# A change to a kernel

A Trainium2 kernel in Tile. Each change is traced through the code before it is run; then its result is given, and at the end why.

## The inputs

From the reference program:

~~~python
D_MODEL = 1024
BATCH = 1
SEQ = 256
DEPTH = 1
HEAD_DIM = 64
MIX_WIDTH = D_MODEL
ATTN_HEADS = 6
ATTN_KV_HEADS = 2
ATTN_GROUP = ATTN_HEADS // ATTN_KV_HEADS
ATTN_WIDTH = ATTN_HEADS * HEAD_DIM
ATTN_KV_WIDTH = ATTN_KV_HEADS * HEAD_DIM
WINDOW = 128
BLOCK_Q = 128
N_BUCKETS = 32
MAX_EXACT = N_BUCKETS // 2
MAX_DISTANCE = WINDOW
RWKV_HEADS = 6
RWKV_HEAD_DIM = 64
RWKV_WIDTH = RWKV_HEADS * RWKV_HEAD_DIM
D_DECAY_LORA = 32
D_AAA_LORA = 32
D_MV_LORA = 16
D_GATE_LORA = 64
RWKV_SHIFT_COLS = 3 * RWKV_WIDTH + D_DECAY_LORA + D_AAA_LORA + D_GATE_LORA
MEM_TOKENS = 256
MEM_HEADS = 4
MEM_WIDTH = MIX_WIDTH - ATTN_WIDTH - RWKV_WIDTH
IN_BASE = ATTN_WIDTH + 2 * ATTN_KV_WIDTH + RWKV_SHIFT_COLS + MEM_WIDTH
D_FF = 2816
CONV_WIDTH = 3
EPS = 1e-6
GN_EPS = 64e-5
L2_EPS = 1e-12
MOBA_HEADS = 8
MOBA_HEAD_DIM = 64
MOBA_BLOCK = 256
MOBA_TOPK = 3
MOBA_Q_CHUNK = 64
DIFF_HEADS = 4
DIFF_HEAD_DIM = 64
ATTN_Q_BLOCK = 128
ROPE_THETA = 10000.0
N_GROUPS = 4
EXPERT_TOPK = 2
def setup_inputs(seed=0):
    out = dict(first_inputs(seed))
    for name, value in second_inputs(seed + 1).items():
        if name != "x":
            out[name + "_2"] = value
    return out
def setup_inputs(seed=0):
    import zlib
    import numpy as np
    out = dict(_drawn_inputs(seed))
    spreads = {}
    factors = {'attn_q_norm': 3.748,
     'attn_k_norm': 3.945,
     'attn_sinks': 8.0,
     'rwkv_w2': 2.744,
     'rwkv_k_k': 3.917,
     'rwkv_ln_b': 7.286,
     'mem_norm_g': 5.857,
     'mem_q_norm': 8.0,
     'mem_k_norm': 8.0,
     'conv_b': 3.394,
     'b_ada_2': 3.362,
     'norm1_g_2': 8.0,
     'lambda_q1_2': 8.0,
     'lambda_k1_2': 8.0,
     'lambda_q2_2': 3.106,
     'lambda_k2_2': 7.409,
     'diff_subln_g_2': 8.0,
     'norm2_g_2': 7.447,
     'b_group_2': 8.0,
     'b_expert_2': 22.271,
     'final_g_2': 8.266}
    for name, (base, spread) in spreads.items():
        noise = np.random.default_rng([zlib.crc32(name.encode()), seed]).standard_normal(out[name].shape)
        drawn = base * np.exp(spread * noise) if base else spread * noise
        out[name] = jnp.asarray(drawn.astype(out[name].dtype))
    for name, factor in factors.items():
        out[name] = (out[name] * factor).astype(out[name].dtype)
    return out
~~~

## The kernel

This version passes the check below. Parts that the changes do not touch are left out, as marked.

~~~python
import math
from contextlib import ExitStack
import numpy as np
import concourse.bass as bass
import concourse.tile as tile
from concourse import mybir
F32 = mybir.dt.float32
F32R = mybir.dt.float32r
BF = mybir.dt.bfloat16
I32 = mybir.dt.int32
U32 = mybir.dt.uint32
AF = mybir.ActivationFunctionType
OP = mybir.AluOpType
AX = mybir.AxisListType
PS = bass.MemoryType.PSUM
T = 256
D = 1024
NE = 32
CAP = 32
EG = 4
OC = 64
NMORE = 9
NRAW = 6
# ... lines 24 to 31 stand in the diff
SEQ = "PMMMPMMMPMMDGMMDGDDGDDDBGBD"
SQ = 1
E4 = 3
EA = 1
E1 = ()
E2 = 0
E3 = 1
FB = 22
LAM_INIT = 0.8 - 0.6 * math.exp(-0.3 * 0)
HEADS = [0, 2, 4, 1, 3, 5]
def _layout(parts):
    at, n = {}, 0
    for name, w in parts:
        at[name] = (n, n + w)
        n += w
    return at, n
MPAR, NMPAR = _layout([("relb", 6), ("w2", 384), ("lw", 384)])
PAR, NPAR = _layout([
    ("mix_g", 8), ("mem_g", 8), ("ffn_g", 8), ("n1_g", 8), ("mu", 10), ("a0", 3), ("k_k", 3), ("k_a", 3),
    ("r_k", 3), ("ln_w", 3), ("ln_b", 3), ("subln", 1), ("gq", 1), ("gk", 1), ("mgq", 1), ("mgk", 1),
    ("c", 8), ("sinks", 6), ("b_rt", 40), ("conv_b", 44), ("conv_w", 132), ("lam", 256),
])
MCST, NMCST = _layout([("tri", 256), ("gmask", 512), ("lev", 384), ("sel", 2), ("hot", 383)])
# ... lines 55 to 59 left out
def consts_of_shapes():
    a, am = np.zeros((128, NCST), np.float32), np.zeros((128, NMCST), np.float32)
    def put(name, v):
        z, (lo, hi) = (a, CST[name]) if name in CST else (am, MCST[name])
        v = np.asarray(v, np.float32)
        z[:v.shape[0], lo:hi] = v.reshape(v.shape[0], hi - lo)
# ... lines 66 to 110 left out
def pack_params(p):
    a, am = np.zeros((128, NPAR), np.float32), np.zeros((128, NMPAR), np.float32)
    def put(name, v, rows=128):
        z, (lo, hi) = (a, PAR[name]) if name in PAR else (am, MPAR[name])
        z[:rows, lo:hi] = np.asarray(v).reshape(rows, hi - lo)
    def cols(v):
        return np.asarray(v).reshape(-1, 128).T
    put("mix_g", cols(p["mix_norm_g"]))
    put("mem_g", cols(p["mem_norm_g"]))
    put("ffn_g", cols(p["ffn_norm_g"]))
    put("n1_g", cols(p["norm1_g_2"]))
    put("mu", cols(p["rwkv_mu"]))
    put("a0", cols(p["rwkv_a0"]))
    put("k_k", cols(p["rwkv_k_k"]))
    put("k_a", cols(p["rwkv_k_a"]))
    put("r_k", cols(p["rwkv_r_k"]))
    put("ln_w", cols(p["rwkv_ln_w"]))
    put("ln_b", cols(p["rwkv_ln_b"]))
    put("subln", cols(p["diff_subln_g_2"]))
    for name, key in (("gq", "attn_q_norm"), ("gk", "attn_k_norm"), ("mgq", "mem_q_norm"), ("mgk", "mem_k_norm")):
        put(name, np.tile(np.asarray(p[key]).reshape(-1), 2))
    put("c", cols(p["c_2"]))
# ... lines 133 to 135 left out
    put("conv_b", cols(p["conv_b"]))
# ... lines 137 to 139 left out
    lo, hi = MPAR["lw"]
    am[32:64, lo:hi] = np.asarray(p["rwkv_a2"])[0]
    am[64:128, lo:hi] = np.asarray(p["rwkv_g2"])[0]
# ... lines 143 to 146 left out
def body(tc, I, O, dbg=None):
    nc = tc.nc
    dbg = dbg or {}
    with ExitStack() as ctx:
        _body(ctx, tc, nc, I, O, dbg)
def _body(ctx, tc, nc, I, O, dbg):
    V, A, P, SY, G = nc.vector, nc.scalar, nc.tensor, nc.sync, nc.gpsimd
    def pool(stack, name, bufs=1, **kw):
# ... lines 155 to 158 left out
    small = pool(ctx, "small", 3)
# ... lines 160 to 162 left out
    ks, nk = _layout([("cst", NCST), ("par", NPAR), ("row1", D), ("row2", D), ("row0", D),
# ... lines 164 to 169 left out
    x = pool(stx, "xs").tile([128, 2, D], F32, name="x")
    SY.dma_start(cst[:, :128], I["consts"][:, :128])
    for t in range(2):
        SY.dma_start(x[:, t, :], I["x"][0, t * 128:t * 128 + 128, :])
    SY.dma_start(cst[:, 128:], I["consts"][:, 128:])
    SY.dma_start(par, I["pars"])
    hst = ExitStack()
    hip = pool(hst, "his")
    raws = [keep.tile([128, 2048], F32, name=f"raw{i}") for i in range(NRAW)]
    ring = {"raw": list(raws), "hi": [hip.tile([128, 2048], F32R, name=f"hi{i}") for i in range(NHIS)]}
    def slot(k):
        ring[k].append(ring[k].pop(0))
        return ring[k][-1]
    mixc = {}
    def C(name):
        z, (lo, hi) = (cst, CST[name]) if name in CST else (mixc["c"], MCST[name])
        return z[:, lo:hi]
    def R(name, n=None):
        z, (lo, hi) = (par, PAR[name]) if name in PAR else (mixc["p"], MPAR[name])
        return z[:, lo:hi] if n is None else z[:, lo + n:lo + n + 1]
    ident, ones = C("ident"), C("ones")
    turn = {"bank": False, "row": 0, "load": None}
    def row():
        turn["row"] += 1
        return part[f"row{turn['row'] % 3}"]
    def broadcast_row(src, name):
        z = row()
        with tc.issue_after(turn["load"]):
            SY.dma_start(z, src.to_broadcast([128, D]))
        return z
    def dump(name, ap):
        if name in dbg:
            SY.dma_start(dbg[name], ap)
    def pt(name="pt"):
        return psm.tile([128, 512], F32, name=name, tag="ps")
    def at(name="at"):
        return acc.tile([128, 512], F32, name=name, tag="acc")
    def rsqrt(y, v, n, scale=1.0):
        w, u = (small.tile([128, n], F32, name=k, tag=f"{k}{n}") for k in ("rs_w", "rs_u"))
        V.tensor_scalar(y.bitcast(I32), v.bitcast(I32), -0.5, float(0x5f3759df), op0=OP.mult, op1=OP.add)
        V.tensor_tensor(w, y, y, op=OP.mult)
        V.tensor_tensor(w, w, v, op=OP.mult)
        V.scalar_tensor_tensor(w, w, -10.0 / 3, w, op0=OP.add, op1=OP.mult)
        V.scalar_tensor_tensor(u, w, 5.0, y, op0=OP.add, op1=OP.mult)
        V.tensor_tensor(w, u, u, op=OP.mult)
        V.scalar_tensor_tensor(w, w, -0.5 * 0.375 ** 3 * scale, v, op0=OP.mult, op1=OP.mult)
        V.scalar_tensor_tensor(y, w, 1.5 * 0.375 * scale, u, op0=OP.add, op1=OP.mult)
    def squares(ssq, src, n):
        for t in range(2):
            junk = small.tile([128, 512], F32, name="junk", tag="junk", bufs=2)
# ... lines 220 to 224 left out
    def square_sums():
        return small.tile([128, 2, 2], F32, name="ssq", tag="ssq")
    def token_rstd(src, ssq):
# ... lines 228 to 231 left out
        ms = small.tile([128, 2], F32, name="ms", tag="ms")
        V.scalar_tensor_tensor(ms, ssq[:, 0, :], D * 1e-6, ssq[:, 1, :], op0=OP.add, op1=OP.add)
        r = small.tile([128, 2], F32, name="rstd", tag="rstd")
        rsqrt(r, ms, 2, math.sqrt(D))
        return r
    def transposed_split(pl, tmp, src, gain, bias, name, j0=0):
        hi = pl.tile([128, 8, T], F32R, name=name + "h", tag="xTh")
        lo = pl.tile([128, 8, T], F32R, name=name + "l", tag="xTl")
        for jj in range(4):
            p = pt()
# ... lines 242 to 246 left out
            for k in range(2):
                j = 2 * jj + k
                split_scaled(tmp, pv[:, k, :], gain[:, j:j + 1], None if bias is None else bias[:, j:j + 1],
                             hi[:, j, :], lo[:, j, :])
        return chunks(hi), chunks(lo)
    def chunks(z):
        return [z[:, k, :] for k in range(z.shape[1])]
    def split_scaled(pl, src, gain, bias, hi, lo):
        if bias is None:
            A.activation(hi, src, AF.Copy, scale=gain)
            V.scalar_tensor_tensor(lo, src, gain, hi.bitcast(F32), op0=OP.mult, op1=OP.subtract)
        else:
            f = pl.tile([128, T], F32, name="sps", tag="sps", bufs=2)
            A.activation(f, src, AF.Identity, bias=bias, scale=gain)
            V.tensor_copy(hi, f)
            V.tensor_tensor(lo, f, hi.bitcast(F32), op=OP.subtract)
    def norm_xT(pl, src, gain, bias, name, ssq=None):
        with ExitStack() as st:
            tmp = pool(st, "norm_" + name)
            r = token_rstd(src, ssq)
            xn = src if name == "m" else tmp.tile([128, 2, D], F32, name=name + "n", tag="xn")
            for n in range(2):
                f = slice(n * 512, n * 512 + 512)
                turn["xn"] = V.tensor_scalar(xn[:, 0, f], src[:, 0, f], r[:, 0:1], None, op0=OP.mult).ins
                if name in "fi":
                    A.activation(xn[:, 1, f], src[:, 1, f], AF.Copy, scale=r[:, 1:2])
                else:
                    turn["xn"] = V.tensor_scalar(xn[:, 1, f], src[:, 1, f], r[:, 1:2], None, op0=OP.mult).ins
            return transposed_split(pl, tmp, xn, gain, bias, name)
    def hold(later, ins):
        tc.add_manual_dep(later, ins.name, mybir.DependencyInfo(mybir.DependencyClass.Sync, mybir.DependencyReason.DATA),
                          reason="memory is short before")
    def piece(srcs, J, behind=None, rest=(), first=0):
        w = sum(s.shape[-1] for s in srcs)
        out, n = [], max(1, 1024 // w)
        m = 2048 // (n * w) * n
        for i0 in range(first, J, m):
            i1 = min(J, i0 + m)
            rv = slot("raw")[:, :(i1 - i0) * w].rearrange("p (j f) -> p j f", f=w)
            c = 0
            for s in srcs:
                turn["load"] = SY.dma_start(rv[:, :, c:c + s.shape[-1]], s[:, i0:i1, :]).ins
                if behind is not None:
                    hold(turn["load"], behind)
                c += s.shape[-1]
            for j0 in range(i0, i1, n):
                k = min(n, i1 - j0)
                hl = slot("hi")
                hv, lv = (z[:, :k * w].rearrange("p (j f) -> p j f", j=k) for z in (hl[:, :1024], hl[:, 1024:]))
                rh = rv[:, j0 - i0:j0 - i0 + k, :]
                A.activation(hv, rh, AF.Copy)
                (G if j0 in rest else V).tensor_tensor(lv, rh, hv.bitcast(F32), op=OP.subtract)
                out.append((j0, k, hv, lv))
        return out
    def raw_piece(src, J, w):
        out, m = [], 2048 // w
        for i0 in range(0, J, m):
            rv = slot("raw").rearrange("p (j f) -> p j f", f=w)
# ... lines 305 to 307 left out
    def cols(w, a, b):
        return w.rearrange("(j p) n -> p j n", p=128)[:, :, a:b]
    def token_major(xs, ws, w, off=0, start=True, stop=True, dst=None):
        dst = dst or [at() for _ in range(2)]
        for i in range(len(ws)):
            for t in range(2):
                tile_major(xs, ws, w, dst, t, i, i + 1, off, start, stop)
        return dst
    def tile_major(xs, ws, w, dst, t, i0, i1, off=0, start=True, stop=True):
        xh, xl = xs
        d, ts = dst[t][:, :w], slice(t * 128, (t + 1) * 128)
# ... lines 319 to 327 left out
    def feature_major(xs, ws, nb, off=0, alloc=None, each=1):
# ... lines 329 to 352 left out
    def heads(ap, d=64):
        return ap.rearrange("p (h d) -> p h d", d=d)
    def pairs(ap):
        return ap.rearrange("p (c h d) -> p c h d", h=2, d=64)
    def half(h):
        return slice(64 * (h % 2), 64 * (h % 2) + 64)
    def bcast(ap, n):
        return ap[:, :, None].to_broadcast([ap.shape[0], ap.shape[1], n])
    mix = ExitStack()
    mp = pool(mix, "mix")
    cat_h, cat_l = [None] * 8, [None] * 8
# ... lines 364 to 370 left out
        V.tensor_tensor(cat_l[ch], src, cat_h[ch].bitcast(F32), op=OP.subtract)
# ... lines 372 to 392 left out
    stage = [kept[:, a:a + 2048] for a in (lo, lo + 2048)] + raws[5:]
    def modulate():
        ca, k = part["ca"], 0
        A.activation(ca, R("c"), AF.Silu)
        for i in range(3):
            p, f = at("ada"), slice(i * 2048, i * 2048 + 2048)
            for j in range(9):
# ... lines 400 to 403 left out
                else:
                    d = G.dma_start(w, w_ada[j * 128:(j + 1) * 128, f]).ins
                    if k <= len(stage):
                        hold(d, turn["sh"])
# ... lines 408 to 410 left out
                if j < 8:
                    yield
            m = small.tile([128, 512], F32, name="ada", tag="junk", bufs=2)
            A.activation(m, p, AF.Copy)
# ... lines 415 to 417 left out
    with tc.issue_after(turn["xn"]):
# ... lines 419 to 421 left out
    for c0, n in ((8, 2), (0, 4), (4, 4)):
        ws = piece([cols(w_in, 640 + c0 * 128, 640 + (c0 + n) * 128)], 8)
        for k, p in enumerate(feature_major(xs, ws, n)):
            ch = c0 + k
            z = A.activation(SH[:, ch, :], p[:, :T], AF.Copy, scale=omu[:, ch:ch + 1]).ins
            if c0 == 0:
                turn["sh"] = z
# ... lines 429 to 431 left out
    for k, nm, n in (("c", "mconsts", NMCST), ("p", "mpars", NMPAR)):
        mixc[k] = mp.tile([128, n], F32, name=nm)
        SY.dma_start(mixc[k], I[nm])
    ws = piece([cols(w_in, 0, 512)], 8)
    for t, p in enumerate(token_major(xs, ws, 512)):
        r = head_rstd(pp, p, 8, "qkr")
        V.tensor_tensor(heads(qn[:, t, :]), heads(p[:, :384]), bcast(r[:, :6], 64), op=OP.mult)
        for dd in range(2):
            V.tensor_tensor(kn[:, t, :, dd, :], heads(p[:, 384:512]), bcast(r[:, 6:8], 64), op=OP.mult)
    ws = piece([cols(w_in, 512, 640), cols(w_in, 1920, 2176)], 8)
    for t, p in enumerate(token_major(xs, ws, 384)):
        A.activation(va[:, t, :], p[:, :128], AF.Copy)
        r = head_rstd(pp, p[:, 128:384], 4, "qmr")
        V.tensor_tensor(heads(qmn[:, t, :]), heads(p[:, 128:384]), bcast(r, 64), op=OP.mult)
    rst = ExitStack()
    rp = pool(rst, "rw")
    tp = pool(rst, "rwt")
    rw = {}
    def rwkv():
        lay, _ = _layout([("XTf", 1536), ("gv", 768), ("VT", 768), ("BT", 768), ("sc", 4), ("ha0", 4), ("oka", 4), ("hka", 4)])
# ... lines 452 to 456 left out
        for t in range(2):
            p = pt()
# ... lines 459 to 462 left out
        with tc.issue_after(turn["xn"]):
# ... lines 464 to 466 left out
        with tc.issue_after(turn["xn"]):
# ... lines 468 to 475 left out
        def head_sums(src):
            p = pt()
# ... lines 478 to 482 left out
        def expand(src12):
            e = tp.tile([128, 2, 384], F32, name="e12", tag="e12", bufs=1)
            for t in range(2):
                A.activation(heads(e[:, t, :]), bcast(src12[:, t * 6:t * 6 + 6], 64), AF.Copy)
            return e
        def spread(e, c):
            p = pt()
# ... lines 490 to 492 left out
        yield
# ... lines 494 to 497 left out
        s12 = small.tile([128, 12], F32, name="s12")
        V.tensor_scalar(s12, head_sums(sq), 1e-24, None, op0=OP.max)
        r12 = small.tile([128, 12], F32, name="r12")
        rsqrt(r12, s12, 12)
        e12 = expand(r12)
        yield
# ... lines 504 to 507 left out
        lo, hi = slice(0, 64), slice(64, 128)
        def lv(n, b=slice(0, 128)):
# ... lines 510 to 512 left out
        def bank():
            turn["bank"] = not turn["bank"]
            return at() if turn["bank"] else pt()
        def quad(p, n):
            return p[:, n * 256:n * 256 + 256].rearrange("p (k s) -> p k s", k=4)
        def mm4(pv, lhs, rhs):
            for k in range(4):
                for b in (lo, hi):
                    turn["mm"] = P.matmul(pv[b, k, :], lhs(b, k), rhs[b, k, :], start=True, stop=True).ins
# ... lines 522 to 524 left out
        def next_x(Z, XX):
            p, z = bank(), xt("X", 2)
            mm4(quad(p, 0), lambda b, k: Z[b, k, :], XX[:, 0])
            mm4(quad(p, 1), lambda b, k: XX[b, 0, k, :], Z)
            A.activation(z, p.rearrange("p (i k s) -> p i k s", i=2, k=4), AF.Copy)
            return z
        Gt = rp.tile([128, 12, 384], F32, name="Gt")
        XTf = spare["XTf"].rearrange("p (u n) -> p u n", u=12)
        AR1 = rp.tile([128, 3, 2, 128], F32, name="AR1")
        VT = spare["VT"].rearrange("p (t n) -> p t n", t=2)
        BT = spare["BT"].rearrange("p (t n) -> p t n", t=2)
        sc = spare["sc"][:, :3]
        st_ = []
        for c in range(3):
            f = slice(c * 128, (c + 1) * 128)
            Pp = tp.tile([128, 2, 2, 128], F32, name="Pp", bufs=2)
            Pi = tp.tile([128, 2, 128], F32, name="Pi", bufs=2)
            p = pt()
# ... lines 543 to 548 left out
            p = pt()
# ... lines 550 to 553 left out
            p = pt()
            P.matmul(p[:, :T], lw[64:128, f], gd[64:128, :], start=True, stop=True)
            A.activation(gv[:, c, :], p[:, :T], AF.Copy)
# ... lines 557 to 578 left out
            A.activation(AR1[:, c], AR[:, 1], AF.Copy)
            yield
            p = pt()
            for t in range(2):
                P.transpose(p[:, t * 128:(t + 1) * 128], vv_[:, c, t * 128:(t + 1) * 128], ident)
            for k, src in enumerate((Bh, Kh)):
                P.transpose(p[:, 256 + k * 128:384 + k * 128], src[:, 0, :], ident)
            pv = p.rearrange("p (t f) -> p t f", t=4)
            A.activation(VT[:, :, f], pv[:, 0:2, :], AF.Copy)
            A.activation(BT[:, :, f], pv[:, 2:4, :], AF.Copy)
            V.reciprocal(sc[:, c:c + 1], Pp[:, 1, 0, 0:1])
            V.tensor_tensor(sc[:, c:c + 1], sc[:, c:c + 1], Pp[:, 0, 1, 127:128], op=OP.mult)
            yield
            LI = tp.tile([128, 4, 128], F32, name="LI", bufs=3)
            for t in range(2):
                ps = [pt() for _ in range(2)]
                for k, src in enumerate((Bh, Kh)):
                    for h in range(2):
                        b = half(h)
                        P.matmul(ps[h][:, k * 256:k * 256 + 256], src[b, t, :], AR[b, t, :, :], start=True, stop=True)
                for h, p in enumerate(ps):
                    k = 2 * h + t
                    V.tensor_tensor(LI[:, k, :], p[:, :128], gm[:, :128], op=OP.mult)
                    V.tensor_tensor(Gt[:, c * 4 + k, :], p[:, 128:], gm[:, 128:], op=OP.mult)
            V.tensor_tensor(LI, LI, ident[:, None, :].to_broadcast([128, 4, 128]), op=OP.add)
            XX = xt("X", 2)
            for b in (lo, hi):
                V.tensor_tensor(XX[b, 0], LI[b, :, b], lv(0, b), op=OP.mult)
            pv = quad(bank(), 0)
            for k in range(4):
                for b in (lo, hi):
                    P.matmul(pv[b, k, :], XX[b, 0, k, :], ident[b, b], start=True, stop=True)
            A.activation(XX[:, 1], pv, AF.Copy)
            st_.append([LI, XX])
            yield
        for n in range(1, 6):
            Z = []
            for LI, XX in st_:
                Z.append(xt("Z")[:, 0])
                V.tensor_tensor(Z[-1], times_x(LI, XX), lv(n), op=OP.mult)
            yield
            for c in range(3):
                st_[c][1] = next_x(Z[c], st_[c][1])
                if n == NEAR and c == 0:
                    rw["near"] = turn["mm"]
            yield
        for c, (LI, XX) in enumerate(st_):
            V.memset(XTf[hi, c * 4:c * 4 + 4, lo], 0.0)
            pv = quad(bank(), 0)
            for k in range(4):
                P.matmul(pv[hi, k, :], LI[lo, k, hi], XX[lo, 1, k, :], start=True, stop=True)
            E = xt("Z")[:, 0]
            V.tensor_copy(E[hi], pv[hi])
            for b in (lo, hi):
                A.activation(XTf[b, c * 4:c * 4 + 4, b], XX[b, 0], AF.Copy)
            pv = quad(bank(), 0)
            for k in range(4):
# ... lines 636 to 641 stand in the diff
        bon = rp.tile([128, 3, T], F32, name="bon")
        for c in range(3):
            V.tensor_tensor(bon[:, c, :], vv_[:, c, :], spread(e12, c), op=OP.mult)
        def unit(hd, t):
            return (hd // 2) * 4 + (hd % 2) * 2 + t
# ... lines 647 to 695 stand in the diff
            v6 = small.tile([128, 6], F32, name="v6")
            V.tensor_reduce(v6, heads(q6), axis=AX.X, op=OP.add)
            V.tensor_scalar(v6, v6, 1.0 / 64, 64e-5, op0=OP.mult, op1=OP.add)
            r6 = small.tile([128, 6], F32, name="r6")
            rsqrt(r6, v6, 6)
            V.tensor_tensor(heads(Yn[:, t, :]), heads(Yn[:, t, :]), bcast(r6, 64), op=OP.mult)
        for c in range(3):
            p = pt()
            for t in range(2):
                P.transpose(p[:, t * 128:(t + 1) * 128], Yn[:, t, c * 128:(c + 1) * 128], ident)
            yb = lp.tile([128, T], F32, name="yb", tag="yb", bufs=2)
            A.activation(yb, p[:, :T], AF.Identity, scale=R("ln_w", c), bias=R("ln_b", c))
            V.tensor_tensor(yb, yb, bon[:, c, :], op=OP.add)
            V.tensor_tensor(yb, yb, gv[:, c, :], op=OP.mult)
            split_to_cat(yb, 3 + c)
    def transpose_to(dst, src, nch, scale=None):
        for c0 in range(0, nch, 2):
            n = min(2, nch - c0)
            p = pt()
            pv = p.rearrange("p (c t) -> p c t", c=2)
            for k in range(n):
                for t in range(2):
                    P.transpose(pv[:, k, t * 128:(t + 1) * 128],
                                src[t][:, (c0 + k) * 128:(c0 + k + 1) * 128], ident)
            A.activation(dst[:, c0:c0 + n, :], pv[:, :n, :], AF.Copy, scale=1.0 if scale is None else scale)
    def scale_rows(S, n, r):
        for h in range(n):
            if h < E2:
                A.activation(S[:, h, :], S[:, h, :], AF.Copy, scale=r[:, h:h + 1])
            else:
                V.tensor_scalar(S[:, h, :], S[:, h, :], r[:, h:h + 1], None, op0=OP.mult)
    def attention():
        bias_line = drams.tile([6, 383], F32, name="bias_line")
        p = pt()
        P.matmul(p[:6, :383], R("relb")[:33, :], C("hot")[:33, :], start=True, stop=True)
        line = pp.tile([6, 383], F32, name="line")
        A.activation(line, p[:6, :383], AF.Copy)
        SY.dma_start(bias_line, line)
        bias = free["bias"].rearrange("p (h k) -> p h k", h=6)
        skew = drams.tile([6, 128 * 384], F32, name="skew")
        SY.dma_start(skew.rearrange("h (q n) -> q h n", n=384)[:, :, :383],
                     bass.AP(tensor=bias_line.tensor, offset=bias_line.offset, ap=[[0, 128], [383, 6], [1, 383]]))
        SY.dma_start(bias, bass.AP(tensor=skew.tensor, offset=skew.offset + 127,
                                   ap=[[383, 128], [128 * 384, 6], [1, 256]]))
        yield
# ... lines 741 to 743 left out
        yield
        transpose_to(qmT, [qmn[:, t, :] for t in range(2)], 2, gqk[:, 1:2])
        transpose_to(mkT, [mkn[:, t, :] for t in range(2)], 2)
        yield
        PT = []
        for t in range(2):
            K = 128 * (t + 1)
            S = free[f"S{t}"].rearrange("p (h k) -> p h k", h=6)
            for h0, n in ((0, 3), (3, 3)) if t == 0 else ((0, 2), (2, 1), (3, 2), (5, 1)):
                p = pt()
                pv = p.rearrange("p (h k) -> p h k", k=K)
                for k in range(n):
                    h = HEADS[h0 + k]
                    P.matmul(pv[:, k, :], qT[half(h), h // 2, t * 128:(t + 1) * 128], kT[half(h), h // 3, :K],
                             start=True, stop=True)
                V.tensor_tensor(S[:, h0:h0 + n, :], pv[:, :n, :], bias[:, h0:h0 + n, 256 - K:], op=OP.add)
            yield
            m = small.tile([128, 6], F32, name="m6")
            V.tensor_reduce(m, S, axis=AX.X, op=OP.max)
            V.tensor_tensor(m, m, R("sinks"), op=OP.max)
            nm = small.tile([128, 6], F32, name="nm6")
            V.tensor_scalar(nm, m, -1.0, None, op0=OP.mult)
            su = small.tile([128, 6], F32, name="su6")
            for h in range(6):
                A.activation(S[:, h, :], S[:, h, :], AF.Exp, bias=nm[:, h:h + 1], accum_out=su[:, h:h + 1])
            sk = small.tile([128, 6], F32, name="sk6")
            V.tensor_tensor(sk, R("sinks"), m, op=OP.subtract)
# ... lines 771 to 774 left out
            yield
# ... lines 776 to 778 left out
            for i0 in range(0, len(blocks), n):
                p = pt()
                pv = p.rearrange("p (b q) -> p b q", q=128)
                for k, (h, kt) in enumerate(blocks[i0:i0 + n]):
                    P.transpose(pv[:, k, :], S[:, h, kt * 128:(kt + 1) * 128], ident)
                d = Pt[i0 // n] if t == 0 else Pt[0][:, i0:i0 + n]
                A.activation(d, pv[:, :n, :], AF.Copy)
            PT += Pt
            yield
        for c in range(3):
            p = at()
            for h in (2 * c, 2 * c + 1):
                b, i = half(h), HEADS.index(h)
                f = slice((h // 3) * 64, (h // 3) * 64 + 64)
# ... lines 793 to 796 left out
            yield
        for c in range(2):
            p2 = at()
            for hh in range(2):
                h = 2 * c + hh
                b = half(h)
                S = free["S1"][:, hh * 512:hh * 512 + 512].rearrange("p (t k) -> p t k", t=2)
                p = pt()
# ... lines 805 to 807 left out
                nm = small.tile([128, 2], F32, name="nm2")
                V.tensor_reduce(nm, pv, axis=AX.X, op=OP.max, negate=True)
                su = small.tile([128, 2], F32, name="su2")
# ... lines 811 to 814 left out
                yield
                Pm = free["PT1"][:, hh * 512:hh * 512 + 512].rearrange("p (t k) -> p t k", t=2)
                p = pt()
# ... lines 818 to 821 left out
                A.activation(Pm, pv, AF.Copy)
                for kt in range(2):
                    P.matmul(p2[b, :T], mv[:, kt, h * 64:h * 64 + 64], Pm[:, kt, :], start=kt == 0, stop=kt == 1)
                yield
            split_to_cat(p2[:, :T], 6 + c)
    rgen = rwkv()
    mgen, agen = modulate(), attention()
    next(agen)
    for _ in range(EA):
        next(rgen)
        next(mgen)
    mem = pp.tile([128, 2, D], F32, name="mem")
    SY.dma_start(mem, I["mem"][0].rearrange("(t p) d -> p t d", p=128))
    ms_ = norm_xT(pp, mem, R("mem_g"), None, "m")
    for _ in range(E4 - EA):
        next(rgen)
        for _ in range(2):
            next(mgen)
    ws = piece([cols(I["w_mem_kv"][0], 0, 512)], 8)
    for t, p in enumerate(token_major(ms_, ws, 512)):
        A.activation(mv[:, t, :], p[:, 256:], AF.Copy)
        r = head_rstd(pp, p[:, :256], 4, "mkr")
        V.tensor_tensor(heads(mkn[:, t, :]), heads(p[:, :256]), bcast(r, 64), op=OP.mult)
        for _ in range(2):
            next(mgen)
    prst.close()
    def turns(*gens):
        gens = [[g, n, 0] for g, n in gens]
        while gens:
            for q in list(gens):
                for _ in range(q[1]):
                    if next(q[0], gens) is gens:
                        gens.remove(q)
# ... lines 855 to 867 stand in the diff
    ast.close()
    mix.close()
    dump("xmix", x)
    if dbg.get("stop") == "mix":
        return
    fst = ExitStack()
    fp = pool(fst, "ffn")
    fx = ExitStack()
    fxp = pool(fx, "ffnx")
    xs = norm_xT(fxp, x, R("ffn_g"), None, "f", ssq)
    act_h = fp.tile([128, FB, T], F32R, name="act_h")
    act_l = fp.tile([128, FB, T], F32R, name="act_l")
    w_up, w_down = I["w_up"][0], I["w_down"][0]
    cw = R("conv_w").rearrange("p (i f) -> p i f", i=3)
    def conv(p, f):
        u = fp.tile([128, T], F32, name="conv", tag="conv", bufs=4)
        A.activation(u, p[:, :T], AF.Identity, scale=cw[:, 2, f:f + 1], bias=R("conv_b", f))
        V.scalar_tensor_tensor(u[:, 1:], p[:, :T - 1], cw[:, 1, f:f + 1], u[:, 1:], op0=OP.mult, op1=OP.add)
        V.scalar_tensor_tensor(u[:, 2:], p[:, :T - 2], cw[:, 0, f:f + 1], u[:, 2:], op0=OP.mult, op1=OP.add)
        return u
    for i in range(FB // 2):
        ws = piece([cols(w_up, 256 * i, 256 * i + 256), cols(w_up, 2816 + 256 * i, 2816 + 256 * i + 256)], 8)
        ps = [p[:, k * T:(k + 1) * T] for p in feature_major(xs, ws, 4, alloc=pt, each=2)
              for k in range(2)]
        for k in range(2):
            f = 2 * i + k
            g, v = conv(ps[k], f), conv(ps[2 + k], FB + f)
            A.activation(g, g, AF.Silu)
            V.tensor_tensor(v, g, v, op=OP.mult)
            A.activation(act_h[:, f, :], v, AF.Copy)
            V.tensor_tensor(act_l[:, f, :], v, act_h[:, f, :].bitcast(F32), op=OP.subtract)
# ... lines 899 to 901 left out
    def mod_row(k, name):
        rows[name] = broadcast_row(ada_d[:, k * D:(k + 1) * D], name)
    def by_j(z):
        return z.rearrange("p (k j) -> p j k", j=8)
    def modulation():
        V.memset(wr[:, :, 4:8], 0.0)
        with tc.issue_after(turn["load"]):
            SY.dma_start(wr[:, :, 0:4], I["w_group_2"][0].rearrange("(j p) e -> p j e", p=128))
            SY.dma_start(wr[:, :, 8:40], I["w_expert_2"][0].rearrange("(j p) e -> p j e", p=128))
            for c, k in ((0, 0), (8, 1), (16, 3)):
                SY.dma_start(m1[:, c:c + 8], ada_d[0, k * D:(k + 1) * D].rearrange("(c p) -> p c", p=128))
        yield
        V.scalar_tensor_tensor(a1, m1[:, 8:16], 1.0, R("n1_g"), op0=OP.add, op1=OP.mult)
        n2 = broadcast_row(I["norm2_g_2"], "n2")
        yield
        mod_row(4, "a2")
        V.scalar_tensor_tensor(rows["a2"], rows["a2"], 1.0, n2, op0=OP.add, op1=OP.mult)
        yield
# ... lines 920 to 922 left out
        V.tensor_reduce(swr, sw.rearrange("p j e -> p e j"), axis=AX.X, op=OP.add)
        p = pt()
        P.matmul(p[:, :40], ones, swr, start=True, stop=True)
        V.tensor_tensor(b_lg, p[:, :40], R("b_rt"), op=OP.add)
        yield
        mod_row(2, "g1")
        yield
        z, sw = row(), fp.tile([128, D], F32, name="shift")
        with tc.issue_after(turn["load"]):
            SY.dma_start(sw, ada_d[:, 3 * D:4 * D].to_broadcast([128, D]))
        yield
        rows["sh2"] = z.rearrange("p (j k) -> p j k", j=8)
        A.activation(rows["sh2"], by_j(sw), AF.Copy)
# ... lines 936 to 940 left out
    for n in range(2):
        dst = None
        for off, J in ((0, 8), (8, 8), (16, 6)):
            ws = piece([w_down[off * 128:(off + J) * 128, n * 512:n * 512 + 512].rearrange("(j p) n -> p j n", p=128)], J)
            dst = token_major((chunks(act_h), chunks(act_l)), ws, 512, off=off, start=off == 0, stop=off == 16, dst=dst)
            next(mod, None)
        for t, p in enumerate(dst):
# ... lines 948 to 960 left out
    with tc.issue_after(turn["xn"]):
        V.tensor_tensor(lj, lq[:, :, 0, :], lq[:, :, 1, :], op=OP.mult)
        V.tensor_reduce(lam[:, 0:2], lj, axis=AX.X, op=OP.add)
        hold(A.activation(lam[:, 0:2], lam[:, 0:2], AF.Exp).ins, turn["mm"])
        V.tensor_tensor(lam[:, 2:3], lam[:, 1:2], lam[:, 0:1], op=OP.subtract)
# ... lines 966 to 971 left out
    w_in2 = I["w_in_2"][0]
# ... lines 973 to 978 left out
    def rope_T(c0, scale, name, tag):
        ws = piece([cols(w_in2, c0, c0 + 512)], 8)
        dst = bp.tile([128, 4, T], F32, name=name, tag=tag, bufs=2)
        ro = []
        for t, p in enumerate(token_major(xs, ws, 512)):
            r1 = bp.tile([128, 512], F32, name="r1", tag="r1", bufs=2)
            r2 = bp.tile([128, 8, 2, 32], F32, name="r2", tag="r2", bufs=2)
            V.tensor_tensor(heads(r1), heads(p), cosb[:, t:t + 1, :].to_broadcast([128, 8, 64]), op=OP.mult)
# ... lines 987 to 994 left out
    def values(c0, name):
        ws = piece([cols(w_in2, c0, c0 + 512)], 8)
        dst = bp.tile([128, 2, 512], F32, name=name, tag="vals", bufs=2)
        for t, p in enumerate(token_major(xs, ws, 512)):
            A.activation(dst[:, t, :], p, AF.Copy)
        return dst
    causal = C("causal")
    def scores(qT, kT, hs, t, su):
        K, n = 128 * (t + 1), len(hs)
        p = pt()
        pv = p.rearrange("p (h k) -> p h k", k=K)
        for k, h in enumerate(hs):
            P.matmul(pv[:, k, :], qT[half(h), h // 2, t * 128:(t + 1) * 128], kT[half(h), h // 2, :K],
# ... lines 1008 to 1010 left out
        nm = small.tile([128, n], F32, name="nm", tag=f"nm{n}")
        V.tensor_reduce(nm, pv[:, :n, :], axis=AX.X, op=OP.max, negate=True)
        S = bp.tile([128, n, K], F32, name="S", tag="S", bufs=4)
# ... lines 1014 to 1016 left out
    def probs_T(dst, S, n, t):
        blocks = [(k, kt) for k in range(n) for kt in range(t + 1)]
        p = pt()
        pv = p.rearrange("p (b q) -> p b q", q=128)
        for i, (k, kt) in enumerate(blocks):
            P.transpose(pv[:, i, :], S[:, k, kt * 128:(kt + 1) * 128], ident)
        A.activation(dst.rearrange("p h k q -> p (h k) q"), pv[:, :len(blocks), :], AF.Copy)
    def moba(qT, kT, vm):
        PT0, PT1 = {}, {}
        for hh in range(2):
            hs = [hh, hh + 2, hh + 4, hh + 6]
            su = small.tile([128, 4], F32, name="su4")
# ... lines 1029 to 1033 left out
            for k, h in enumerate(hs):
                PT0[h] = (d, k)
            yield
            for a in range(2):
                su = small.tile([128, 2], F32, name="su2b")
# ... lines 1039 to 1045 left out
                yield
        for c in range(4):
            p = at()
            for h in (2 * c, 2 * c + 1):
                b, f = half(h), slice(h * 64, h * 64 + 64)
# ... lines 1051 to 1055 left out
            A.activation(o_h[0][:, c, :], p[:, :T], AF.Copy)
            V.tensor_tensor(o_l[0][:, c, :], p[:, :T], o_h[0][:, c, :].bitcast(F32), op=OP.subtract)
            yield
    def proj_d(z):
        z.append(rope_T(1536, 0.125, "qdT", "qT2"))
        yield
        z.append(rope_T(2048, None, "kdT", "kT2"))
        yield
        z.append(values(2560, "vd"))
        yield
    def diff(qT, kT, vd):
        for t in range(2):
            K, n = 128 * (t + 1), 4 // (t + 1)
            po = at()
            for h0 in range(0, 4, n):
                S, sus = [], []
                for comp in range(2):
                    su = small.tile([128, n], F32, name="sud", tag=f"sud{n}")
# ... lines 1074 to 1081 left out
                yield
                d = bp.tile([128, n, t + 1, 128], F32, name="ATd", tag="PT", bufs=7)
                probs_T(d, S[0], n, t)
                for k in range(n):
                    f = slice((h0 + k) * 128, (h0 + k) * 128 + 128)
                    for kt in range(t + 1):
                        P.matmul(po[:, f], d[:, k, kt, :], vd[:, kt, f], start=kt == 0, stop=kt == t)
                yield
            sq = bp.tile([128, 512], F32, name="osq", tag="r1", bufs=2)
            A.activation(sq, po, AF.Square)
            v4 = small.tile([128, 4], F32, name="v4")
            V.tensor_reduce(v4, heads(sq, 128), axis=AX.X, op=OP.add)
            V.tensor_scalar(v4, v4, 1.0 / 128, 1e-6, op0=OP.mult, op1=OP.add)
            r4 = small.tile([128, 4], F32, name="r4")
            rsqrt(r4, v4, 4)
            on = bp.tile([128, 512], F32, name="on", tag="r2", bufs=2)
            V.tensor_tensor(heads(on, 128), heads(po, 128), bcast(r4, 128), op=OP.mult)
            yield
            p = pt()
# ... lines 1101 to 1103 left out
            ts = slice(t * 128, t * 128 + 128)
            A.activation(o_h[1][:, :, ts], pv, AF.Copy, scale=sgain)
            for h in range(4):
                V.scalar_tensor_tensor(o_l[1][:, h, ts], pv[:, h, :], sgain, o_h[1][:, h, ts].bitcast(F32),
                                       op0=OP.mult, op1=OP.subtract)
# ... lines 1109 to 1153 left out
    def logits(n, t):
        p, ts = pt(), slice(t * 128, (t + 1) * 128)
# ... lines 1156 to 1169 left out
    ws = piece([cols(I["w_out_2"][0], 0, 512)], 8)
    for t, p in enumerate(token_major(mhl, ws, 512)):
        added(0, t, p, ssq)
    ws = piece([cols(I["w_out_2"][0], 512, D)], 8)
    ps = [at() for _ in range(2)]
# ... lines 1175 to 1188 left out
    def overflow(op, rk1, val, xa, g2, x):
# ... lines 1190 to 1196 left out
        for rnd in range(-(-(T - CAP) // OC)):
            V.memset(cur, 0.0)
            with tc.For_i(0, NE, 1) as e:
# ... lines 1200 to 1229 left out
                for i, w in enumerate((wg, wu)):
                    raw = raw_piece(lambda a, b: w[bass.ds(e, 1), :, :].rearrange("o (p j) f -> p (o j) f", j=8)[:, a:b, :],
# ... lines 1232 to 1244 left out
                raw = raw_piece(lambda a, b: wd[bass.ds(e, 1), :, :].rearrange("o (p j) d -> p (o j) d", j=4)[:, a:b, :],
# ... lines 1246 to 1289 left out
    V.tensor_reduce(ei, em, axis=AX.X, op=OP.add)
# ... lines 1291 to 1296 left out
    V.scalar_tensor_tensor(e2, over(gi, 2), 8.0, e2, op0=OP.mult, op1=OP.add)
# ... lines 1298 to 1352 left out
        V.tensor_reduce(iv, w4, axis=AX.X, op=OP.add)
        return back, iv
    def load(w, e, k0, n, k, d):
        rv = slot("raw")[:, :n * d].rearrange("p (j f) -> p j f", f=d)
# ... lines 1357 to 1360 left out
        ws = [load(w, EG * g + e, 4 * half, 4, 8, 512) for e in range(EG)]
# ... lines 1362 to 1365 left out
    def hidden(pg, pu):
        h = ep.tile([128, 512], F32, name="h", tag="h", bufs=2)
        A.activation(h, pg, AF.Silu)
        V.tensor_tensor(h, h, pu, op=OP.mult)
        p = pt()
        pv = p.rearrange("p (q s) -> p q s", q=4)
        hv = h.rearrange("p (f q) -> p q f", q=4)
# ... lines 1373 to 1379 left out
        for half in range(2):
# ... lines 1381 to 1423 left out
        V.tensor_tensor(es, es, gw, op=OP.mult)
        V.tensor_tensor(wts, ew, over(es, 2), op=OP.mult)
# ... lines 1426 to 1437 left out
    behind = None
    for g in range(NG):
        pg, pu = at("pg"), at("pu")
# ... lines 1441 to 1455 left out
        behind = g, (pg, pu), home
# ... lines 1457 to 1495 left out
def kernel(**inputs):
# ... lines 1497 to 1500 left out
    I = {n: nc.dram_tensor(f"in_{n}_dram", a.shape, mybir.dt.from_np(a.dtype), kind="ExternalInput").ap()
# ... lines 1502 to 1507 left out
~~~

## The check

Each version is built for the chip and then run in the instruction-level simulator with its race detector on. The run must end, and the outputs must be finite and agree with the reference within bounds. A version can fail by a data race, a semaphore race, a deadlock, NaN or inf, wrong values, a read of memory that it has not written, or a refusal by the build. The simulator fills memory that was never written with NaN and refuses most reads of bytes that still belong to an earlier tile. Tile gives a tile its slot at its first write; tiles of one tag take their slots in the order in which the code first writes them, while other ready work may be reordered; a deadlock over slots is found when the kernel is built.

## Change 1, to the kernel above

~~~diff
--- before.py
+++ after.py
@@ -24,8 +24,9 @@
 NHIS = 4
 NEAR = 3
 RW = 3
-AW = 2
+AW = 3
 MW = 4
+OW = 2
 XTB = 4
 M0 = 1
 GPA = "aa"
@@ -636,6 +637,7 @@
                 P.matmul(pv[lo, k, :], E[hi, k, :], XX[hi, 0, k, :], start=True, stop=True)
             V.tensor_copy(XTf[lo, c * 4:c * 4 + 4, hi], pv[lo])
         yield
+        rw["levels"] = True
         b12 = small.tile([128, 12], F32, name="b12")
         V.tensor_copy(b12, head_sums(rk))
         e12 = expand(b12)
@@ -647,49 +649,56 @@
         cat_chunks(lp, "catr", (3, 4, 5))
         ST = lp.tile([128, 3, 64], F32, name="ST")
         Yn = lp.tile([128, 2, 384], F32, name="Yn")
+        feats = [slice(hd * 64, hd * 64 + 64) for hd in range(6)]
+        def with_v(t, k, stop=False):
+            ps = [pt()] if t == 0 else [pt(), pt()]
+            z = [ps[0][:, f] if t == 0 else ps[hd % 2][:, hd // 2 * 64:hd // 2 * 64 + 64] for hd, f in enumerate(feats)]
+            for hd, f in enumerate(feats):
+                P.matmul(z[hd], Gt[:, unit(hd, t), k * 128:k * 128 + 128], VT[:, t, f], start=hd < len(ps),
+                         stop=stop and hd >= 6 - len(ps))
+            return [(heads(p[:, :384]), slice(0, 6)) for p in ps] if t == 0 else [
+                (heads(p[:, :192]), slice(h, 6, 2)) for h, p in enumerate(ps)], z
+        def with_state(z, k, stop):
+            for hd in range(6):
+                P.matmul(z[hd], AR1[half(hd), hd // 2, k, :], ST[half(hd), hd // 2, :], start=False,
+                         stop=stop and hd >= 4)
+        pr, py = with_v(0, 1, True), None
         for t in range(2):
             RS = lp.tile([128, 384], F32, name="RS", tag="RS", bufs=2)
             yield
-            for hh in range(2):
-                p = at()
+            if t:
+                with_state(pr[1], 0, True)
+            for z, h in pr[0]:
+                V.tensor_copy(heads(RS)[:, h, :], z)
+            pu = pt()
+            for hd, f in enumerate(feats):
+                P.matmul(pu[:, f], XTf[:, unit(hd, t), :], RS[:, f], start=True, stop=True)
+            py = with_v(t, 2)
+            yield
+            U = lp.tile([128, 384], F32, name="U", tag="U", bufs=2)
+            V.tensor_copy(U, pu[:, :384])
+            if t == 0:
+                p = pt()
                 for c in range(3):
-                    hd, g = 2 * c + hh, slice(c * 64, c * 64 + 64)
-                    P.matmul(p[:, g], Gt[:, unit(hd, t), 128:256], VT[:, t, hd * 64:hd * 64 + 64],
-                             start=True, stop=t == 0)
-                    if t:
-                        P.matmul(p[:, g], AR1[half(hd), c, 0, :], ST[half(hd), c, :], start=False, stop=True)
-                V.tensor_copy(pairs(RS)[:, :, hh, :], heads(p[:, :192]))
-            p = at()
-            for hd in range(6):
-                f = slice(hd * 64, hd * 64 + 64)
-                P.matmul(p[:, f], XTf[:, unit(hd, t), :], RS[:, f], start=True, stop=True)
-            yield
-            U = lp.tile([128, 384], F32, name="U", tag="U", bufs=2)
-            V.tensor_copy(U, p[:, :384])
-            if t == 0:
-                p = at()
-                for hd in range(6):
-                    f = slice(hd * 64, hd * 64 + 64)
-                    d = p[half(hd), (hd // 2) * 64:(hd // 2) * 64 + 64]
-                    P.matmul(d, BT[:, 0, f], U[:, f], start=True, stop=False)
-                    P.matmul(d, BT[:, 1, f], VT[:, 0, f], start=False, stop=True)
+                    for k in range(2):
+                        for hd in (2 * c, 2 * c + 1):
+                            f = feats[hd]
+                            P.matmul(p[half(hd), c * 64:c * 64 + 64], BT[:, k, f], (VT[:, 0, f] if k else U[:, f]),
+                                     start=k == 0, stop=k == 1)
                 for c in range(3):
                     V.tensor_scalar(ST[:, c, :], p[:, c * 64:(c + 1) * 64], sc[:, c:c + 1], None, op0=OP.mult)
-            yield
-            s6 = small.tile([128, 3, 2], F32, name="s6")
-            yv = pairs(Yn[:, t, :])
-            for hh in range(2):
-                p = at()
-                for c in range(3):
-                    hd, g = 2 * c + hh, slice(c * 64, c * 64 + 64)
-                    u, f = unit(hd, t), slice(hd * 64, hd * 64 + 64)
-                    P.matmul(p[:, g], Gt[:, u, 256:384], VT[:, t, f], start=True, stop=False)
-                    P.matmul(p[:, g], Gt[:, u, 0:128], U[:, f], start=False, stop=t == 0)
-                    if t:
-                        P.matmul(p[:, g], AR1[half(hd), c, 1, :], ST[half(hd), c, :], start=False, stop=True)
-                V.tensor_reduce(s6[:, :, hh], heads(p[:, :192]), axis=AX.X, op=OP.add)
-                V.tensor_scalar(s6[:, :, hh], s6[:, :, hh], 1.0 / 64, None, op0=OP.mult)
-                V.tensor_tensor(yv[:, :, hh, :], heads(p[:, :192]), bcast(s6[:, :, hh], 64), op=OP.subtract)
+                pr = with_v(1, 1)
+            yield
+            if t:
+                with_state(py[1], 1, False)
+            for hd, f in enumerate(feats):
+                P.matmul(py[1][hd], Gt[:, unit(hd, t), 0:128], U[:, f], start=False, stop=hd >= (4 if t else 5))
+            s6 = small.tile([128, 6], F32, name="s6")
+            for z, h in py[0]:
+                V.tensor_reduce(s6[:, h], z, axis=AX.X, op=OP.add)
+            V.tensor_scalar(s6, s6, 1.0 / 64, None, op0=OP.mult)
+            for z, h in py[0]:
+                V.tensor_tensor(heads(Yn[:, t, :])[:, h, :], z, bcast(s6[:, h], 64), op=OP.subtract)
             yield
             q6 = lp.tile([128, 384], F32, name="q6", tag="q6", bufs=2)
             A.activation(q6, Yn[:, t, :], AF.Square)
@@ -855,13 +864,49 @@
                         break
     lst = ExitStack()
     lp = pool(lst, "rwl")
-    turns((rgen, RW), (agen, AW), (mgen, MW))
-    ring["raw"] = raws[5:] + raws[:5]
+    wo = {}
+    def attended():
+        yield from agen
+        rw["attended"] = True
+    def modulated():
+        yield from mgen
+        rw["modulated"] = True
+    def w_out():
+        while not all(k in rw for k in ("attended", "modulated", "levels")):
+            yield
+        ring["raw"] = raws[5:] + raws[:5]
+        rv = {}
+        for j in (0, 2, 6, 4):
+            z = slot("raw").rearrange("p (j f) -> p j f", f=D)
+            turn["load"] = SY.dma_start(z, cols(I["w_out"][0], 0, D)[:, j:j + 2, :]).ins
+            rv[j], rv[j + 1] = z[:, 0, :], z[:, 1, :]
+        for t in range(2):
+            for n in range(2):
+                wo[t, n] = at()
+        def add(j):
+            hl = slot("hi")
+            hv, lv = hl[:, :1024], hl[:, 1024:]
+            A.activation(hv, rv[j], AF.Copy)
+            V.tensor_tensor(lv, rv[j], hv.bitcast(F32), op=OP.subtract)
+            for t in range(2):
+                ts = slice(t * 128, (t + 1) * 128)
+                for n in range(2):
+                    d, f = wo[t, n], slice(n * 512, n * 512 + 512)
+                    P.matmul(d, cat_h[j][:, ts], hv[:, f], start=j == 0, stop=False)
+                    P.matmul(d, cat_h[j][:, ts], lv[:, f], start=False, stop=False)
+                    P.matmul(d, cat_l[j][:, ts], hv[:, f], start=False, stop=j == 5)
+        wo["add"] = add
+        for j in (0, 1, 2, 6, 7):
+            add(j)
+            yield
+    turns((rgen, RW), (attended(), AW), (modulated(), MW), (w_out(), OW))
+    for j in (3, 4, 5):
+        wo["add"](j)
     ssq = square_sums()
     for n in range(2):
-        ws = piece([cols(I["w_out"][0], n * 512, n * 512 + 512)], 8, behind=rw["near"])
-        for t, p in enumerate(token_major((cat_h, cat_l), [ws[0], ws[3], ws[1], ws[2]], 512)):
-            V.tensor_tensor(x[:, t, n * 512:n * 512 + 512], p, x[:, t, n * 512:n * 512 + 512], op=OP.add)
+        f = slice(n * 512, n * 512 + 512)
+        for t in range(2):
+            V.tensor_tensor(x[:, t, f], wo[t, n], x[:, t, f], op=OP.add)
         squares(ssq, x, n)
     lst.close()
     rst.close()
~~~

### Trace

1. The diff, hunk by hunk.
- Constants: `AW` 2 to 3, new `OW = 2`; only the interleave in `turns` changes.
- `rw["levels"] = True` is set after the last use of `bank()`.
- RWKV tail: its PSUM tiles move from `at()` (tag `acc`) to `pt()` (tag `ps`). `with_v` and `with_state` pack several heads into one bank, `s6` becomes `[128, 6]`, and `pr` and `py` stay open across yields.
- `w_out()`: four DMAs into raw slots, four `at()` tiles `wo[t, n]` held to the end, and `add(j)` using `slot("hi")`. The `behind=rw["near"]` hold goes. `x` is updated from `wo`.

2. `with_v(0, 1, True)`. Does one `start` serve six groups in a bank?
- `ps` has one tile, so `start=hd < 1` holds for hd 0 only and `stop` for hd 5.
- Each output is `ps[0][:, hd*64:hd*64+64]` on 128 partitions.
- The Trainium skill, "PSUM — Partial Sum Buffer", states that the first flag clears the bits over the whole bank in the quadrants written. A matmul without it overwrites where the bit is clear, provided the groups use disjoint columns.
- Columns 0-63 through 320-383 are disjoint, so hd 1-5 overwrite. `heads(RS)[:, 0:6, :]` receives all 384 columns, and `k=1` selects `Gt[..., 128:256]` as before.

3. `with_v(1, k)` and `with_state`.
- There are two tiles. hd 0, 2, 4 go to `ps[0]` columns 0, 64, 128; hd 1, 3, 5 go to `ps[1]`. `start` is set on hd 0 and hd 1, the first write of each bank.
- `with_state` adds `AR1[half(hd), hd // 2, k, :]` against `ST[half(hd), hd // 2, :]`. Row tile 0-63 writes only `ps[0]` and row tile 64-127 only `ps[1]`, so two row tiles never share a bank.
- No `start` lands in these banks between groups, because each live tile owns its bank. The bits are set and the sum accumulates.
- `stop=hd >= 4` falls on the last matmul of each bank. `slice(h, 6, 2)` maps the three column blocks to heads h, h+2, h+4. That mapping matches `pairs(RS)[:, :, hh, :]`.
- For `pr`, k=0 with `Gt[128:256]`; for `py`, k=1 with `Gt[256:384]` and then `Gt[0:128]` times `U`. The terms are the same as the removed ones.

4. The `ST` matmuls, reordered to c, k, hd. Does hd 1's `start` clear hd 0's open group?
- For c=0, hd 0 writes partitions 0-63 and hd 1 writes 64-127. The zero region covers only the quadrants written, so the two groups are independent.
- k=1 then accumulates on each.
- c=1 clears the bits in the bank after c=0 has finished, and c=0's data stays. `ST` is written at t=0, before `with_state` reads it at t=1.

5. `s6`. Both strided halves `s6[:, h]` are written before the full scaling, and `bcast(s6[:, h], 64)` gives `[128, 3, 64]`, the shape of `z`. Each VectorE instruction here has at most one PSUM input. The step closes.

6. Slots of tag `ps`.
- t=0: `pr0`, then `pu0` and `py0`. `pr0` frees after the RS copy and `pu0` after the U copy. Then come `p` and the two `pr1` tiles, while `py0` waits for its U matmuls, written after the next yield.
- At that point `py0` and both `pr1` tiles are held, three slots, with `p` transient.
- t=1: `pu1` is taken after the `pr1` copies, then two `py1` tiles, three again.
- Another generator's `pt()` in those yields needs a fourth slot, which `p` gives back without depending on later `ps` writes.
- PSUM has 8 banks. The pool sizes at lines 155-162 are left out. `wo` needs four `acc` slots, which leaves at most four for `ps`, and four suffices for the count above.

7. Slots of tag `acc`.
- `w_out` takes four `at()` tiles only after `attended`, `modulated` and `levels` are set. By then attention's `p` and `p2`, `at("ada")` and `bank()` have traced all their uses.
- The remaining RWKV code uses only `pt()`. No later `acc` request therefore waits behind `wo`.
- `rope`, MoE and `token_major` requests come after the `x` adds that release `wo`.

8. Raw slots. Which tiles do the four DMAs overwrite?
- The ring becomes `[raw5, raw0, raw1, raw2, raw3, raw4]`. j=0 goes to raw5, j=2 to raw0, j=6 to raw1 and j=4 to raw2.
- The old code took the same ring with `w=512`, `n=2`, `m=4`: two slots per `piece` and two pieces, so raw5, raw0, raw1 and raw2. The slot set is unchanged, but the writes are now traced before the RWKV tail ends.
- `stage` uses `raws[5:]`, and modulate has finished before raw5 is overwritten.
- The RWKV tail still reads `spare["XTf"]`, `VT`, `BT`, `gv` and `sc`. Their layout sums to 1536+768+768+768+16 = 3856 floats. That exceeds one raw tile of 2048, so two tiles would be needed, and raw3 and raw4 are the two left untouched.
- The backing of `spare` and `free` (lines 372-392, 452-456) is left out. `free` serves attention, which is complete by then.
- The printed lines show no alias with raw0-raw2. Tile orders the write after earlier reads, so dropping `hold` removes only a timing edge.

9. `add(j)`.
- `cols(w_out, 0, D)[:, j:j+2, :]` is `[128, 2, 1024]`, which fills the 2048-wide tile. `rv[0..7]` are all defined, with rv3 in raw0 and rv4, rv5 in raw2, and no other `slot("raw")` call falls before the last `add`.
- `hv` is an `F32R` slice written by ScalarE and `lv` by VectorE, as in `piece`. The four `hi` tiles rotate; Tile orders each rewrite after the matmuls that read it.
- The order is 0, 1, 2, 6, 7, 3, 4, 5. `start=j == 0` is on the first matmul of each tile and `stop=j == 5` on the last. Each `d` is `[128, 512]`, one bank.
- `cat_h[0..2]` and `cat_h[6..7]` are written by attention before `attended` is set. Chunks 3-5 are written by `split_to_cat(yb, 3 + c)` before `turns` returns.
- The three terms hi·hi, hi·lo and lo·hi form the split product, and all eight row chunks are summed.

10. Queue cycles. `wo` groups stay open on TensorE while the RWKV matmuls run in other banks. `add(3..5)` is traced after the VectorE work it needs. The final add reads one PSUM input and writes `x` in place, and `squares(ssq, x, n)` follows both t.

11. Weighing. No printed line yields a certain fault. The possible ones rank as follows: a `ps` slot deadlock at build if that pool holds fewer than four (step 6), then an overwrite of live RWKV data through raw0-raw2 (step 8), then an objection to `start=False` first writes. The riskiest new access is the shared-bank write in `with_v`, closed by `start=hd < len(ps)` on disjoint columns. The long `acc` hold is closed by the `while not all(...)` gate. The forecast is a pass.

Verdict before the run: it passes the check (chance of passing: 66 in 100).

### Result

The version passed the check. It also gave the right result on a Trainium2 chip.

## Why change 1 passed

A near version failed with a data race:

~~~text
PsumBankConflict: PSUM bank conflict (core 0): PE WRITE(pt_2125) and the earlier PE WRITE(pt_2125) both use PSUM bank 6, partitions 0-31, and nothing orders them: the earlier instruction is PE instruction #1196 and engine PE is only synchronized with PE instructions through #1159. PSUM collision: two Tensor Engine matmuls from different row tiles (stationary operands at SBUF partitions 0 and 64, tiling mode 64x128) write the same PSUM bank quadrant (partitions 0-127 and 0-127) without ordering. The PE array runs different row tiles of one tiling mode concurrently; on trn2 this is NRT error 1004 (PSUM_COLLISION) at 4 or more fp32 columns per matmul and silently wrong sums at 1-2 columns.
[cut]
~~~

From that version to this one (the hunks that bear on the fault; 2 others are left out):

~~~diff
--- before.py
+++ after.py
@@ -652,13 +652,15 @@
         feats = [slice(hd * 64, hd * 64 + 64) for hd in range(6)]
         def with_v(t, k, stop=False):
-            p = pt()
+            ps = [pt()] if t == 0 else [pt(), pt()]
+            z = [ps[0][:, f] if t == 0 else ps[hd % 2][:, hd // 2 * 64:hd // 2 * 64 + 64] for hd, f in enumerate(feats)]
             for hd, f in enumerate(feats):
-                P.matmul(p[:, f], Gt[:, unit(hd, t), k * 128:k * 128 + 128], VT[:, t, f], start=hd == 0,
-                         stop=stop and hd == 5)
-            return p
-        def with_state(p, k, stop):
-            for hd, f in enumerate(feats):
-                P.matmul(p[:, f], AR1[half(hd), hd // 2, k, :], ST[half(hd), hd // 2, :], start=False,
-                         stop=stop and hd == 5)
+                P.matmul(z[hd], Gt[:, unit(hd, t), k * 128:k * 128 + 128], VT[:, t, f], start=hd < len(ps),
+                         stop=stop and hd >= 6 - len(ps))
+            return [(heads(p[:, :384]), slice(0, 6)) for p in ps] if t == 0 else [
+                (heads(p[:, :192]), slice(h, 6, 2)) for h, p in enumerate(ps)], z
+        def with_state(z, k, stop):
+            for hd in range(6):
+                P.matmul(z[hd], AR1[half(hd), hd // 2, k, :], ST[half(hd), hd // 2, :], start=False,
+                         stop=stop and hd >= 4)
         pr, py = with_v(0, 1, True), None
         for t in range(2):
~~~

The weakest place was `with_state`. Its stationary operand `AR1[half(hd), hd // 2, k, :]` starts at SBUF partition 0 for even heads and at 64 for odd heads, so the two sets run in different row tiles, and each writes 64 columns on all 128 PSUM partitions. The Trainium skill, "PSUM — Partial Sum Buffer", states that different row tiles may not write one bank at the same time, and that software must order them; queue order on TensorE is not enough. The message states the same rule.

The near version took one `p = pt()` and wrote `p[:, f]` for all six heads. The message reports two PE writes to `pt_2125`, bank 6, with stationary operands at partitions 0 and 64 in tiling mode 64x128. It names no source line; the pair is likely an even and an odd head in `with_state`.

The passing version takes `[pt(), pt()]` at t=1 and picks `ps[hd % 2]`: heads 0, 2, 4 share one bank and heads 1, 3, 5 another. `start=hd < len(ps)` gives each bank one first flag. At t=0 one bank is safe, since `with_state` is not called and `Gt` spans 128 partitions. The code before the change was protected by one `at()` per `hh`. The chip run gave the right result.

The trace in hindsight. Step 3 decided it: row tile 0-63 writes only `ps[0]`, 64-127 only `ps[1]`. Step 11 ranked the `start` packing as riskiest; the near version broke on row tiles.

The sum in step 8 holds: 1536+768+768+768 = 3840, and four entries of 4 make it 3856. The counts in step 6 hold too: at t=1 `pu1` plus two `py1` tiles are three. Whether the `ps` pool holds four slots rested on an unseen pool size, and step 11 listed that as a risk.

Steps 6 and 8 rested on left-out lines. The result settles the slot deadlock, the raw0-raw2 overwrite and the doubt about `start=False` first writes: none occurred.

To carry over. When matmuls of several heads are packed into one PSUM tile, check the start partition of each stationary operand: operands sliced at partitions 0 and 64 are different row tiles, and if they run in one tiling mode and write the same quadrants they need separate PSUM tiles, or a wait or an explicit drain between them.
